# A stack of attention, RWKV and convolutional feed-forward stages over 512 tokens

A Trainium2 kernel in Tile, and a series of changes to it. Each change is traced through the code, then its result is given.

The kernel keeps activations as eight feature blocks of 128 partitions by 512 tokens and passes them through attention, RWKV and convolutional feed-forward stages. Matrix products run on the tensor engine into PSUM banks with tags such as `lin`, `acc`, `att`, `chn` and `yt`. Most projections use three products of operands split into a high and a low `F32R` part. The scalar and vector engines evacuate banks into 2 KiB SBUF tiles, drawn from one pool of 33 `b` slots and from a per-phase tag `pb`, and `spill` and `fetch` move rows through DRAM tiles on the sync queue. Semaphores are generated from each tile's access history, and a slot passes to the next tile of its tag once every access of the old tile is done.

## The inputs

The reference program's inputs, by name, type and shape:

~~~text
x: float32 [1, 512, 1024]
norm_tok: float32 [2, 1024]
norm_ch: float32 [2, 1024]
ffn_w_up: float32 [2, 1024, 5632]
ffn_conv_w: float32 [2, 3, 5632]
ffn_conv_b: float32 [2, 5632]
ffn_w_down: float32 [2, 2816, 1024]
swa_w_qkv: float32 [1, 1024, 1536]
swa_q_gain: float32 [1, 64]
swa_k_gain: float32 [1, 64]
swa_sinks: float32 [1, 16]
swa_w_o: float32 [1, 1024, 1024]
rwkv_mu: float32 [1, 6, 1024]
rwkv_w_r: float32 [1, 1024, 1024]
rwkv_w_k: float32 [1, 1024, 1024]
rwkv_w_v: float32 [1, 1024, 1024]
rwkv_w0: float32 [1, 2, 1024]
rwkv_w1: float32 [1, 2, 1024, 64]
rwkv_w2: float32 [1, 2, 64, 1024]
rwkv_a0: float32 [1, 2, 1024]
rwkv_a1: float32 [1, 2, 1024, 64]
rwkv_a2: float32 [1, 2, 64, 1024]
rwkv_g1: float32 [1, 1024, 160]
rwkv_g2: float32 [1, 160, 1024]
rwkv_k_k: float32 [1, 1024]
rwkv_k_a: float32 [1, 1024]
rwkv_r_k: float32 [1, 16, 64]
rwkv_lnx_w: float32 [1, 1024]
rwkv_lnx_b: float32 [1, 1024]
rwkv_w_o: float32 [1, 1024, 1024]
mla_w_down: float32 [0, 1024, 672]
mla_cq_gain: float32 [0, 384]
mla_ckv_gain: float32 [0, 256]
mla_w_uq: float32 [0, 384, 1536]
mla_w_ukv: float32 [0, 256, 2048]
mla_q_gain: float32 [0, 96]
mla_k_gain: float32 [0, 96]
mla_w_o: float32 [0, 1024, 1024]
mem_2: float32 [1, 256, 1024]
norm_mix_2: float32 [1, 1024]
w_in_2: float32 [1, 1024, 6656]
w_gate_2: float32 [1, 1024, 3072]
b_gate_2: float32 [1, 3072]
a_q_norm_2: float32 [1, 64]
a_k_norm_2: float32 [1, 64]
a_lambda_q1_2: float32 [1, 64]
a_lambda_k1_2: float32 [1, 64]
a_lambda_q2_2: float32 [1, 64]
a_lambda_k2_2: float32 [1, 64]
a_subln_2: float32 [1, 128]
b_q_norm_2: float32 [1, 128]
b_k_norm_2: float32 [1, 128]
mem_norm_2: float32 [1, 1024]
w_mem_kv_2: float32 [1, 1024, 1024]
c_q_norm_2: float32 [1, 128]
c_k_norm_2: float32 [1, 128]
w_branch_2: float32 [1, 3, 512, 1024]
w_out_2: float32 [1, 1024, 1024]
norm_ffn_2: float32 [1, 1024]
w_ffn_gate_2: float32 [1, 1024, 2816]
w_ffn_up_2: float32 [1, 1024, 2816]
w_ffn_down_2: float32 [1, 2816, 1024]
~~~

## The kernel

This version passes the check below. Parts that the changes do not touch are left out, as marked.

~~~python
from contextlib import ExitStack, contextmanager
import concourse.bass as bass
import concourse.tile as tile
import numpy as np
from concourse import mybir
F32 = mybir.dt.float32
F32R = mybir.dt.float32r
AF = mybir.ActivationFunctionType
ALU = mybir.AluOpType
AX = mybir.AxisListType
PSUM = bass.MemoryType.PSUM
P = 128
T = 512
D = 1024
KB = D // P
NT = T // P
FF = 2816
FB = FF // P
EPS = 1e-6
class Builder:
    def __init__(self, tc, ctx, ap, blocks=33):
        self.tc, self.nc, self.ap = tc, tc.nc, ap
        self.dp = ctx.enter_context(tc.tile_pool(name="drm", bufs=1, space=bass.MemoryType.DRAM))
        self.bp = ctx.enter_context(tc.tile_pool(name="blk", bufs=blocks))
        self.cp = ctx.enter_context(tc.tile_pool(name="cst", bufs=1))
        self.flip, self.dram, self.mem = 0, {}, None
    def blk(self, dt=F32, shape=None):
        return self.bp.tile(shape or [P, T], dt, name="b", tag="b")
    @contextmanager
    def phase(self, name, blocks, weights=True, **banks):
        self.nph = blocks
        with ExitStack() as st:
            def pool(tag, **kw):
                return st.enter_context(self.tc.tile_pool(name=name + tag, bufs=1, reuse_waits="tile", **kw))
# ... lines 35 to 41 left out
    def psum(self, name, **banks):
        self.banks = banks
        with self.tc.tile_pool(name=name + "p", bufs=1, reuse_waits="tile", space=PSUM) as self.pp:
            yield
    def pb(self, dt=F32):
        return self.ph.tile([P, T], dt, name="pb", tag="pb", bufs=self.nph)
    def lin(self):
        return self.bank("lin")
    def bank(self, tag):
        return self.pp.tile([P, T], F32, name=tag, tag=tag, bufs=self.banks[tag])
    def acc(self):
        return self.bank("acc")
    def att(self):
        return self.bank("att")
    def po(self):
        return self.bank("po")
    def sml(self, n, tag="s", bufs=None, dt=F32):
        return self.ph.tile([P, n], dt, name=tag, tag=f"{tag}{n}", bufs=bufs or 4)
    def const(self, name, dt=F32, pool=None):
        shape = list(self.ap[name].shape)
        t = (pool or self.cp).tile(shape, dt, name=name, tag=name)
        self.nc.sync.dma_start(out=t, in_=self.ap[name])
        return t
    def weights(self, src):
        nc = self.nc
        n = src.shape[-1]
        raw = self.wp.tile([P, 1024], F32, name="raw", tag="raw", bufs=4)
        nc.sync.dma_start(out=raw[:, :n], in_=src)
        wh = self.wp.tile([P, 1024], F32R, name="wh", tag="wh", bufs=2)
        wl = self.wp.tile([P, 1024], F32R, name="wl", tag="wl", bufs=2)
        nc.scalar.activation(wh[:, :n], raw[:, :n], AF.Copy)
        nc.vector.tensor_tensor(out=wl[:, :n], in0=raw[:, :n], in1=wh[:, :n].bitcast(F32), op=ALU.subtract)
        return wh, wl
    def split(self, src, h=None, l=None):
        nc = self.nc
        if h is None:
            h, l = self.blk(F32R), self.blk(F32R)
        nc.scalar.activation(h, src, AF.Copy)
        nc.vector.tensor_tensor(out=l, in0=src, in1=h.bitcast(F32), op=ALU.subtract)
        return h, l
    def mm3(self, ps, wh, wl, xh, xl, start, stop, shared=False):
        mm = self.nc.tensor.matmul
        mm(ps, lhsT=wh, rhs=xh, start=start, stop=False, skip_group_check=shared)
        mm(ps, lhsT=wh, rhs=xl, start=False, stop=False, skip_group_check=shared)
        mm(ps, lhsT=wl, rhs=xh, start=False, stop=stop, skip_group_check=shared)
    @staticmethod
    def end(steps):
        while True:
            try:
                next(steps)
            except StopIteration as stop:
                return stop.value
    def lin_block(self, src, hs, nt=T):
        return self.end(self.block_steps(src, hs, nt))
    def block_steps(self, src, hs, nt=T):
# ... lines 97 to 107 left out
    def lin_tok(self, src, hs, cols, nt=NT, t0=0):
        return self.end(self.tok_steps(src, hs, cols, nt, t0))
# ... lines 110 to 127 left out
    class Norm:
        def __init__(self, b, gain, parts=True):
            self.b, self.gain, self.hs, self.sum, self.parts = b, gain, [], None, parts
        def feed(self, x):
# ... lines 132 to 148 left out
        def rows(self):
            b, nc = self.b, self.b.nc
            ps = b.acc()
            nc.tensor.matmul(ps, lhsT=b.ones, rhs=self.sum, start=True, stop=True)
            return b.rsqrt(ps, 1.0 / D, b.eps, b.blk())
        def cols(self):
            b, nc = self.b, self.b.nc
            ps = b.acc()
            for t in range(NT):
                nc.tensor.matmul(ps[:, t:t + 1], lhsT=self.sum[:, t * P:(t + 1) * P], rhs=b.ones[:, 0:1],
                                 start=True, stop=True)
            return b.rsqrt(ps[:, :NT], 1.0 / D, b.eps, b.sml(NT, "rc", 2))
    def rsqrt(self, src, scale, bias, out):
        self.nc.scalar.activation(out, src, AF.Ln, scale=scale, bias=bias)
        self.nc.scalar.activation(out, out, AF.Exp, scale=-0.5)
        return out
    def log_exp(self):
        self.tc.keep_in_program_order(self.nc.scalar.preload_act_table_set("natural_log_exp_and_others"))
    def evac(self, out, in_):
        self.flip ^= 1
        if self.flip:
            self.nc.scalar.activation(out, in_, AF.Copy)
        else:
            self.nc.vector.tensor_copy(out, in_)
    def setup(self):
        nc = self.nc
        self.ident = self.const("c_ident")
        self.ones = self.cp.tile([P, P], F32, name="ones", tag="ones")
        nc.vector.memset(self.ones, 1.0)
        self.epst = self.cp.tile([P, 1], F32, name="epst", tag="epst")
# ... lines 179 to 186 left out
    def v(self, name):
        o, n = VEC[name]
        return self.vec[:, o:o + n]
    def swa(self, norm):
# ... lines 191 to 195 left out
        gq = self.ph.tile([P, 64], F32, name="gq", tag="gq")
# ... lines 197 to 199 left out
        nsink = self.ph.tile([P, 16], F32, name="nsink", tag="nsink")
        nc.vector.tensor_scalar(nsink, sinks, -1.0, None, op0=ALU.mult)
        kT = [self.ph.tile([P, 4, T], F32R, name=f"swa_k{i}", tag=f"swa_k{i}") for i in range(2)]
        vt = [self.ph.tile([P, 256], F32, name="v", tag="v", bufs=4) for _ in range(NT)]
# ... lines 204 to 212 left out
        def heads(raw, ss, t, g):
# ... lines 214 to 225 left out
            return n3
        def keys(t, raw, ss):
            kn = heads(raw, ss, t, gk)[:, :, None, :].to_broadcast([P, 4, 2, 64])
            kd = [self.pb(F32R).rearrange("p (h two d) -> p h two d", two=2, d=64) for _ in range(2)]
            nc.scalar.activation(kd[0], kn, AF.Copy)
            nc.vector.tensor_tensor(out=kd[1], in0=kn, in1=kd[0].bitcast(F32), op=ALU.subtract)
            for i in range(2):
                ps = self.acc()
                for j in range(4):
                    nc.tensor.transpose(ps[:, j * P:(j + 1) * P], kd[i][:, j].rearrange("p two d -> p (two d)").bitcast(F32),
                                        self.ident)
                self.evac(kT[i][:, :, t * P:(t + 1) * P], ps.rearrange("p (h t) -> p h t", t=P))
        qT = {}
        def queries(g, t, raw, ss):
            qn = heads(raw, ss, t, gq)
            q = self.pb(F32R)
            q4 = q.rearrange("p (h two d) -> p h two d", two=2, d=64)
            nc.scalar.activation(q4[:, :, 0], qn, AF.Copy)
            nc.vector.tensor_tensor(out=q4[:, :, 1], in0=qn, in1=q4[:, :, 0].bitcast(F32), op=ALU.subtract)
            return g, t, q
        def stack(g, t, q):
            ps = self.acc()
            for j in range(4):
                nc.tensor.transpose(ps[:, j * P:(j + 1) * P], q[:, j * P:(j + 1) * P].bitcast(F32), self.ident)
            qT[g, t] = self.blk(F32R)
            self.evac(qT[g, t], ps)
        groups = [(i, kvh) for kvh in range(4) for i in range(NT)]
        def window(i):
            lo, hi = max(0, i - 1), min(NT, i + 2)
            return lo, hi - lo
# ... lines 256 to 265 left out
        def softmax(i, kvh, ps):
# ... lines 267 to 271 left out
            for j in range(4):
                s = self.pb() if kvh < 2 else self.blk()
                nc.vector.tensor_tensor_reduce(out=s[:, :w], in0=ps[j][:, :w], in1=mk, scale=1.0, scalar=-3e38,
                                               op0=ALU.add, op1=ALU.max, accum_out=mx[:, j:j + 1])
                sc.append(s)
            neg = self.sml(4, "ng", 6)
            nc.vector.scalar_tensor_tensor(out=neg, in0=mx, scalar=-1.0, in1=nsink[:, 4 * kvh:4 * kvh + 4],
# ... lines 279 to 283 left out
            for j in range(4):
                nc.scalar.activation(sc[j][:, :w], sc[j][:, :w], AF.Exp, bias=neg[:, j:j + 1],
                                     accum_out=sm[:, j:j + 1])
            nc.vector.tensor_tensor(out=den, in0=den, in1=sm, op=ALU.add)
            nc.vector.reciprocal(den, den)
            return sc, den
        def turn(i, kvh, sc, den):
            lo, nb = window(i)
            pts = []
            for kb in range(nb):
# ... lines 294 to 296 left out
                pt = self.pb()
                self.evac(pt, ps)
                pts.append(pt)
            return pts, den
        def values(i, kvh, pts, den):
# ... lines 302 to 312 left out
            return (ot,)
        def finish(i, kvh, ot):
            if i == 0:
                oT.extend((self.pb(F32R), self.pb(F32R)) for _ in range(2))
            ps = self.acc()
            for j in range(2):
                nc.tensor.transpose(ps[:, j * P:(j + 1) * P], ot[:, j * P:(j + 1) * P], self.ident)
            for j in range(2):
                h, l = oT[2 * kvh + j]
                c = slice(i * P, (i + 1) * P)
                nc.scalar.activation(h[:, c], ps[:, j * P:(j + 1) * P], AF.Copy)
                nc.vector.tensor_tensor(out=l[:, c], in0=ps[:, j * P:(j + 1) * P], in1=h[:, c].bitcast(F32),
                                        op=ALU.subtract)
        oT = []
        def project(part):
# ... lines 328 to 331 left out
            if part == 5:
                for t in range(NT):
                    nc.scalar.activation(vt[t], ps[t], AF.Copy, scale=rc[:, t:t + 1])
            else:
                todo[part] = [(t, *begin(ps[t], t)) for t in range(NT)]
        def run(steps):
            for _ in steps:
                pass
        todo, rc = {}, None
        with self.psum("swa1", lin=2, att=3, acc=3):
            run(project(4))
            steps = project(5)
            for t in todo[4]:
                keys(*t)
                next(steps, None)
            run(steps)
            run(project(0))
            steps = project(1)
            for t in todo[0]:
                stack(*queries(0, *t))
                next(steps, None)
            run(steps)
            stages = ((2, turn), (3, values), (4, finish))
            got, last = {}, None
            for n in range(len(groups) + stages[-1][0]):
# ... lines 357 to 364 left out
                if last:
                    stack(*last)
                last = queries(g + 1, *todo[g + 1][i]) if g < 3 else None
                for back, stage in stages:
                    m = n - back
# ... lines 370 to 374 left out
        return oT
    def project(self, src, hs, norm, perm=False):
        def order(t):
            return t.rearrange("p (i r) -> p r i", r=4) if perm else t
        for n in range(KB):
            ps = self.lin_block(src[n], hs)
            x = self.blk()
            self.nc.vector.tensor_tensor(out=x.rearrange("p (r i) -> p r i", r=4) if perm else x, in0=order(self.x[n]),
# ... lines 383 to 386 left out
    def rwkv_front(self, norm):
        nc, ap = self.nc, self.ap
        C = 64
        NC = T // C
        self.log_exp()
        rb = norm.rows()
        bones = self.const("c_rw_bones", pool=self.ph)
        rst = self.const("c_rw_rst", pool=self.ph)
        oka = self.ph.tile([P, KB], F32, name="oka", tag="oka")
# ... lines 396 to 400 left out
        def mix(i, get=self.pb):
            hs = []
            for n in range(KB):
                if len(hp) == n:
                    h = self.ph.tile([P, T + 2], F32, name="h", tag="h", bufs=KB)
                    nc.gpsimd.memset(h[:, 0:1], 0.0)
                    nc.gpsimd.memset(h[:, T + 1:T + 2], 0.0)
                    nc.vector.scalar_tensor_tensor(out=h[:, 1:T + 1], in0=self.x[n], scalar=g[:, n:n + 1], in1=rb,
                                                   op0=ALU.mult, op1=ALU.mult)
                    s = self.ph.tile([P, T], F32, name="xx", tag="xx", bufs=KB)
                    nc.vector.tensor_tensor(out=s, in0=h[:, 0:T], in1=h[:, 2:T + 2], op=ALU.add)
                    nc.vector.scalar_tensor_tensor(out=s, in0=s, scalar=0.5, in1=h[:, 1:T + 1], op0=ALU.mult,
                                                   op1=ALU.subtract)
                    self.spill("x", n, self.x[n])
                    hp.append(h)
                    xx.append(s)
                m = self.blk()
                nc.vector.scalar_tensor_tensor(out=m, in0=xx[n], scalar=mu[:, i * KB + n:i * KB + n + 1],
                                               in1=hp[n][:, 1:T + 1], op0=ALU.mult, op1=ALU.add)
                hs.append(self.split(m, get(F32R), get(F32R)))
            return hs
        def block(name, p, hs, keep=True):
            t = self.blk()
            self.evac(t, self.lin_block(ap[f"rw_{name}"][p], hs))
            if keep:
                self.spill(name, p, t)
            return t
        def padded():
            return self.ph.tile([P, NC, C + 1], F32, name="cp", tag="cp", bufs=3)
        for _ in self.mem or self.memory():
            pass
        hs = mix(0)
        self.x = [None] * KB
        def first(i, name, j, func):
            ps = self.lin_block(ap[f"rw_{name}1"][j], low[i])
            if func is not None:
                t = self.blk()
                nc.scalar.activation(t, ps, func)
                ps = t
            return self.split(ps)
        low = {1: mix(1), 4: mix(4, self.blk)}
        for p in (0, 1, 2):
            block("r", p, hs)
        zw = first(1, "w", 0, AF.Tanh)
        low[5] = mix(5)
        for p in (3, 4):
            block("r", p, hs)
        sg = [first(5, "g", j, AF.Sigmoid) for j in range(2)]
        hk = mix(2)
        za = first(4, "a", 0, None)
        for p in (5, 6, 7):
            block("r", p, hs)
        hv = mix(3)
        def low_rank(p):
            col = slice(p, p + 1)
            a = []
            for d in range(2):
                wh, wl = self.weights(ap["rw_l2"][d][p])
                for i, (n, z) in enumerate((("w", zw), ("a", za))):
                    ps = self.lin()
                    self.mm3(ps, wh[:, i * P:(i + 1) * P], wl[:, i * P:(i + 1) * P], z[0], z[1], True, True)
                    bias = self.v(n + "0")[:, d * KB + p:d * KB + p + 1]
                    if i:
                        a.append(self.blk())
                        nc.scalar.activation(a[d], ps, AF.Sigmoid, bias=bias)
                    else:
                        t, cp = padded(), padded()
                        nc.vector.memset(t[:, :, 0:1], 0.0)
                        nc.scalar.activation(t[:, :, 1:], ps.rearrange("p (c t) -> p c t", t=C), AF.Sigmoid, bias=bias)
                        nc.vector.tensor_tensor_scan(out=cp.rearrange("p c t -> p (c t)"), data0=rst,
                                                     data1=t.rearrange("p c t -> p (c t)"), initial=0.0,
                                                     op0=ALU.mult, op1=ALU.add)
                        if d:
                            nc.vector.tensor_tensor(out=t, in0=cp[:, :, C:].to_broadcast([P, NC, C + 1]), in1=cp,
                                                    op=ALU.subtract)
                            cp = t
                        self.spill(f"c{d}", p, cp.rearrange("p c t -> p (c t)"))
            t = self.blk()
            self.evac(t, self.lin_block(ap["rw_g2"][p], sg))
            self.spill("g", p, t)
            k = block("k", p, hk, False)
            sq = self.blk()
            nc.scalar.activation(sq, k, AF.Square, scale=self.v("k_k")[:, col])
            ps = self.acc()
            nc.tensor.matmul(ps, lhsT=bones, rhs=sq, start=True, stop=True)
            nc.vector.tensor_scalar(sq, ps, 1e-24, None, op0=ALU.max)
            return k, sq, a
        def keys(p, k, sq, a):
            col = slice(p, p + 1)
            self.rsqrt(sq, 1.0, 0.0, sq)
            kk = self.blk()
            nc.vector.scalar_tensor_tensor(out=kk, in0=k, scalar=self.v("k_k")[:, col], in1=sq, op0=ALU.mult,
                                           op1=ALU.mult)
            self.spill("kk", p, kk)
            for d in range(2):
                b = self.blk()
                nc.vector.tensor_tensor(out=b, in0=kk, in1=a[d], op=ALU.mult)
                self.spill(f"b{d}", p, b)
                nc.scalar.activation(a[d], a[d], AF.Identity, scale=ka[:, col], bias=oka[:, col])
                nc.vector.tensor_tensor(out=a[d], in0=a[d], in1=k, op=ALU.mult)
                self.spill(f"k{d}", p, a[d])
            r = self.fetch("r", p)
            nc.vector.tensor_tensor(out=sq, in0=a[0], in1=a[1], op=ALU.add)
            nc.vector.scalar_tensor_tensor(out=r, in0=r, scalar=self.v("r_k")[:, col], in1=sq, op0=ALU.mult,
                                           op1=ALU.mult)
            ps = self.acc()
            nc.tensor.matmul(ps, lhsT=bones, rhs=r, start=True, stop=True)
            t = block("v", p, hv)
            nc.vector.tensor_tensor(out=r, in0=t, in1=ps, op=ALU.mult)
            self.spill("bonus", p, r)
        todo = []
        for p in range(0, KB, 2):
            done, todo = todo, [(n, *low_rank(n)) for n in (p, p + 1)]
            self.log_exp()
            for t in done:
                keys(*t)
        for t in todo:
            keys(*t)
    def spill(self, name, p, t):
        if name not in self.dram:
            self.dram[name] = self.dp.tile([KB, P, t.shape[-1]], F32, name=f"{name}d")
        self.nc.sync.dma_start(out=self.dram[name][p], in_=t)
    def fetch(self, name, p, t=None):
        t = self.blk() if t is None else t
        self.nc.sync.dma_start(out=t, in_=self.dram[name][p])
        return t
    def rwkv_scan(self):
        nc, ap = self.nc, self.ap
        C = 64
        NC = T // C
        CD = float(np.exp(-0.5))
        masks = self.const("c_rw_mask", pool=self.ph)
        bones = self.const("c_rw_bones", pool=self.ph)
        cent = self.const("c_rw_cent", pool=self.ph)
        gne = self.ph.tile([P, 1], F32, name="gne", tag="gne")
        nc.vector.memset(gne, 64e-5)
        self.log_exp()
        def c3(t):
            return t.rearrange("p (c t) -> p c t", t=C)
        def lane():
            return self.ph.tile([P, 32, 32], F32, name="lane", tag="lane", bufs=3)
        def prepare(p, q, at):
            kk, r = self.fetch("kk", p), self.fetch("r", p)
            res = []
            for d in range(2):
                e = self.ph.tile([P, NC, C + 1], F32, name="cp", tag="cp", bufs=3)
                self.fetch(f"c{d}", p, e.rearrange("p c t -> p (c t)"))
                b, k = (self.fetch(f"{n}{d}", p) for n in "bk")
                ei, ee = (e[:, :, 1:], e[:, :, :C]) if d == 0 else (e[:, :, :C], e[:, :, 1:])
                iv = self.pb()
                nc.scalar.activation(c3(iv), ei, AF.Exp, scale=CD)
                nc.scalar.activation(e, e, AF.Exp, scale=-CD)
                dc = self.ph.tile([P, NC], F32, name="dc", tag="dc", bufs=8)
# ... lines 554 to 570 left out
                for h in range(2):
                    ps = [self.acc() for j in range(2)]
                    for c in range(4):
                        s = slice(c * P, (c + 1) * P)
                        for j in range(2):
                            nc.tensor.matmul(ps[j][:, s], lhsT=bk[h][64 * j:64 * j + 64, s],
                                             rhs=ar[h][64 * j:64 * j + 64, s], start=True, stop=True)
                    for j in range(2):
                        nc.vector.tensor_tensor(
# ... lines 580 to 583 left out
                for h in range(2):
# ... lines 585 to 588 left out
                    t = self.blk()
                    nc.scalar.activation(t, ps, AF.Copy)
                    bt.append(t)
                res.append([ar, bt, None, dc])
            return res
        def values(res, v):
            uvs = [[], []]
            for h in range(2):
                ps = self.acc()
                vv = self.blk()
                nc.scalar.activation(vv.rearrange("p (c a t) -> p c a t", a=2, t=C),
                                     c3(v)[:, h * 4:h * 4 + 4, None, :].to_broadcast([P, 4, 2, C]), AF.Copy)
                for c in range(4):
                    s = slice(c * P, (c + 1) * P)
                    nc.tensor.transpose(ps[:, s], vv[:, s], self.ident)
                for d in range(2):
                    t = self.blk()
                    vo, uo = (0, C) if d == 0 else (C, 0)
                    nc.gpsimd.memset(t[uo:uo + C, :], 0.0)
                    nc.scalar.activation(t[vo:vo + C, :], ps[vo:vo + C, :], AF.Copy)
                    uvs[d].append(t)
            for d in range(2):
                res[d][2] = uvs[d]
        def invert(at):
            quads = [(1, 0), (1, 32), (0, 64), (0, 96)]
            lo, hi = slice(0, 64), slice(64, 128)
            X = lane()
            for d, o in quads:
                for h in range(2):
                    nc.scalar.activation(X[o:o + 32, h * 16:h * 16 + 16, :], at[d][h][o:o + 32, :, o:o + 32], AF.Copy)
            L = lane()
            nc.vector.transpose(out=L[hi], in_=X[hi].rearrange("p m t -> p t m"))
            nc.vector.transpose(out=L[lo].rearrange("p i j -> p j i"), in_=X[lo].rearrange("p m t -> p t m"))
            X = lane()
            nc.vector.tensor_copy(X, L)
            nc.vector.memset(X.rearrange("p i j -> p (i j)")[:, 0:1024:33], 1.0)
            for j in range(1, 31):
                n = 31 - j
                tmp = self.ph.tile([P, 256], F32, name="tmp", tag="tmp", bufs=2)[:, :n * j].rearrange("p (n j) -> p n j", j=j)
                nc.vector.tensor_tensor(out=tmp, in0=L[:, j + 1:, j:j + 1].to_broadcast([P, n, j]),
                                        in1=X[:, j:j + 1, :j].to_broadcast([P, n, j]), op=ALU.mult)
                nc.vector.tensor_tensor(out=X[:, j + 1:, :j], in0=X[:, j + 1:, :j], in1=tmp, op=ALU.add)
            et = lane()
            for d, o in ((0, 64), (1, 32)):
                x = X[o:o + 32]
                nc.vector.transpose(out=et[o:o + 32].rearrange("p m s -> p s m"),
                                    in_=x.rearrange("p i j -> p j i") if d == 0 else x)
            E = lane()
            nc.vector.transpose(out=E[hi].rearrange("p m t -> p t m"), in_=X[hi])
            nc.vector.transpose(out=E[lo].rearrange("p m t -> p t m"), in_=X[lo].rearrange("p i j -> p j i"))
            q = lane()
            spec = {0: (64, 96), 1: (32, 0)}
            for h in range(2):
                ps = self.bank("chn")
                for m in range(16):
                    for d in range(2):
                        a, b = spec[d]
                        nc.tensor.matmul(ps[b:b + 32, m * 32:(m + 1) * 32], lhsT=at[d][h][a:a + 32, m, b:b + 32],
                                         rhs=et[a:a + 32, h * 16 + m, :], start=True, stop=True)
                for d in range(2):
                    b = spec[d][1]
                    nc.scalar.activation(q[b:b + 32, h * 16:h * 16 + 16, :],
                                         ps[b:b + 32].rearrange("p (m x) -> p m x", x=32), AF.Copy)
            for h in range(2):
                ps = self.bank("chn")
                for m in range(16):
                    for d in range(2):
                        a, b = spec[d]
                        nc.tensor.matmul(ps[a:a + 32, m * 32:(m + 1) * 32], lhsT=q[b:b + 32, h * 16 + m, :],
                                         rhs=E[b:b + 32, h * 16 + m, :], start=True, stop=True)
                for d in range(2):
                    a, b = spec[d]
                    nc.scalar.activation(at[d][h][a:a + 32, :, b:b + 32],
                                         ps[a:a + 32].rearrange("p (m x) -> p m x", x=32), AF.Copy)
                for d, o in quads:
                    nc.scalar.activation(at[d][h][o:o + 32, :, o:o + 32], E[o:o + 32, h * 16:h * 16 + 16, :], AF.Copy)
        def chain(g, prep, at):
            st, ys = {}, []
            for q in range(2):
                values(prep[q], self.fetch("v", 2 * g + q))
                ys.append(self.bank("yt"))
                for d in range(2):
                    s = self.ph.tile([P, P], F32, name="st", tag="st", bufs=8)
# ... lines 672 to 674 left out
            rows = [(slice(0, C), slice(C, P)), (slice(C, P), slice(0, C))]
            def mm(out, lhsT, rhs, start=False):
                nc.tensor.matmul(out, lhsT=lhsT, rhs=rhs, start=start, stop=True, skip_group_check=True)
            def copy(q, out, in_, scale=None):
                if q == 0:
                    nc.scalar.activation(out, in_, AF.Copy, scale=1.0 if scale is None else scale)
                elif scale is None:
                    nc.vector.tensor_copy(out, in_)
                else:
                    nc.vector.tensor_scalar(out, in_, scale, None, op0=ALU.mult)
            def before(step, q):
                b = self.bank("chn")
                ops = []
                for d in range(2):
                    ar, bt, uv, dc = prep[q][d]
                    c = step if d == 0 else NC - 1 - step
                    h, c4 = c // 4, c % 4
                    ops.append((ar[h][:, c4 * P:c4 * P + P], bt[h][:, c4 * P:c4 * P + P],
                                uv[h][:, c4 * P:c4 * P + P], dc[:, c:c + 1], st[q, d],
                                [at[d][h][:, (q * 2 + j) * 4 + c4] for j in range(2)],
                                ys[q][:, c * C:(c + 1) * C], b[:, (2 + d) * P:(3 + d) * P], *rows[d]))
                for j in range(2):
                    for ar, bt, uv, dc, s, m, y, n, rr, aa in ops:
# ... lines 698 to 700 left out
            for step in range(NC):
                last = step == NC - 1
                nxt = []
                for q in range(2):
# ... lines 705 to 711 left out
                    w = self.ph.tile([P, P], F32, name="w", tag="w", bufs=4)
# ... lines 713 to 715 left out
                            mm(y, s, ar[:, rr])
                    for j in range(2):
                        for ar, bt, uv, dc, s, m, y, n, rr, aa in ops:
                            mm(b[aa, P + 64 * j:P + 64 * j + 64], m[j][aa, aa], w[aa, js[j]])
                    for ar, bt, uv, dc, s, m, y, n, rr, aa in ops:
                        copy(q, uv[aa], b[aa, P:2 * P])
                    if not last:
                        for ar, bt, uv, dc, s, m, y, n, rr, aa in ops:
                            for j in range(2):
                                mm(n[js[j], js[j]], bt[:, js[j]], uv[:, js[j]])
                        for ar, bt, uv, dc, s, m, y, n, rr, aa in ops:
                            copy(q, s, n, dc)
                        nxt.append(before(step + 1, q))
                    for d, (ar, bt, uv, dc, s, m, y, n, rr, aa) in enumerate(ops):
                        for j in range(2):
                            mm(y[js[j]], uv[:, js[j]], m[j][:, rr], start=not step and d == 0)
                cur = nxt
            return ys
        def finish(p, y):
            col = slice(p, p + 1)
            g, v = self.fetch("g", p), self.fetch("bonus", p)
            yt, sq = self.blk(), self.blk()
            nc.scalar.activation(yt, y, AF.Copy)
            ps = self.acc()
            nc.tensor.matmul(ps, lhsT=cent, rhs=yt, start=True, stop=True)
            nc.scalar.activation(yt, ps, AF.Copy)
            nc.scalar.activation(sq, yt, AF.Square)
            ps = self.acc()
            nc.tensor.matmul(ps, lhsT=bones, rhs=sq, start=True, stop=True)
            self.rsqrt(ps, 1.0 / 64, gne, sq)
            nc.vector.tensor_tensor(out=yt, in0=yt, in1=sq, op=ALU.mult)
            nc.scalar.activation(yt, yt, AF.Identity, scale=self.v("lnx_w")[:, col], bias=self.v("lnx_b")[:, col])
            nc.vector.tensor_tensor(out=yt, in0=yt, in1=v, op=ALU.add)
            nc.vector.tensor_tensor(out=yt, in0=yt, in1=g, op=ALU.mult)
            self.spill("z", p, yt)
        ats, prep = {}, {}
        def ready(g, q):
            if q == 0:
                ats[g] = [[self.ph.tile([P, 16, P], F32, name="at", tag="at", bufs=8) for h in range(2)]
                          for d in range(2)]
            prep[g, q] = prepare(2 * g + q, q, ats[g])
        for q in range(2):
            ready(0, q)
        invert(ats[0])
        for g in range(4):
            ys = chain(g, [prep[g, 0], prep[g, 1]], ats[g])
            if g < 3:
                for q in range(2):
                    ready(g + 1, q)
                invert(ats[g + 1])
            for q in range(2):
                finish(2 * g + q, ys[q])
    def rwkv_out(self, norm):
        zs = [self.split(self.fetch("z", n), self.pb(F32R), self.pb(F32R)) for n in range(KB)]
        self.x = [self.fetch("x", n) for n in range(KB)]
        self.project(self.ap["rw_o"], zs, norm)
    def conv_ffn(self, i, norm):
        nc, ap = self.nc, self.ap
        self.log_exp()
        rb = norm.rows()
        gs = []
        cw = self.v(f"conv{i}")
        def conv(ps, n):
            u = self.ph.tile([P, T + 2], F32, name="u", tag="u", bufs=3)
            nc.gpsimd.memset(u[:, 0:1], 0.0)
            nc.gpsimd.memset(u[:, T + 1:T + 2], 0.0)
            nc.vector.tensor_tensor(out=u[:, 1:T + 1], in0=ps, in1=rb, op=ALU.mult)
            a = self.blk()
            o = 4 * n
            nc.scalar.activation(a, u[:, 0:T], AF.Identity, scale=cw[:, o:o + 1], bias=cw[:, o + 3:o + 4])
            for s in (1, 2):
                nc.vector.scalar_tensor_tensor(out=a, in0=u[:, s:s + T], scalar=cw[:, o + s:o + s + 1], in1=a,
                                               op0=ALU.mult, op1=ALU.add)
            return a
        for n in range(FB):
            ga = conv(self.lin_block(ap[f"ffn_up{i}"][n], norm.hs), n)
            va = conv(self.lin_block(ap[f"ffn_up{i}"][FB + n], norm.hs), FB + n)
            nc.scalar.activation(ga, ga, AF.Silu)
            nc.vector.tensor_tensor(out=va, in0=va, in1=ga, op=ALU.mult)
            gs.append(self.split(va, self.pb(F32R), self.pb(F32R)))
        return gs
    def head_norm(self, ps, rows, ones, dim, gain, out, n=T):
        self.norm_end(*self.norm_begin(ps, rows, n), ones, dim, gain, out, n)
        return out
    def norm_begin(self, ps, rows, n=T):
        nc = self.nc
        raw = self.blk()
        nc.vector.tensor_tensor(out=raw[:, :n], in0=ps, in1=rows[:, :n], op=ALU.mult)
        sq = self.blk()
        nc.scalar.activation(sq[:, :n], raw[:, :n], AF.Square)
        return raw, sq
    def norm_end(self, raw, sq, ones, dim, gain, out, n=T):
        nc = self.nc
        p2 = self.acc()
        nc.tensor.matmul(p2[:, :n], lhsT=ones, rhs=sq[:, :n], start=True, stop=True)
        self.rsqrt(p2[:, :n], 1.0 / dim, self.eps, sq[:, :n])
        halves = [(out, slice(0, P))] if not isinstance(out, list) else list(zip(out, (slice(0, 64), slice(64, P))))
        for t, c in halves:
            nc.vector.scalar_tensor_tensor(out=t[c], in0=raw[c, :n], scalar=gain[c], in1=sq[c, :n], op0=ALU.mult,
                                           op1=ALU.mult)
    def memory(self):
        nc, ap = self.nc, self.ap
        N = 256
        g = self.v("mem_norm")
        hs, total = [], None
        for n in range(0, KB, 2):
            raw = self.blk()
            nc.sync.dma_start(out=raw, in_=ap["memT"][:, n * N:(n + 2) * N])
# ... lines 824 to 830 left out
            for j in range(2):
                c = slice(j * N, (j + 1) * N)
                nc.scalar.activation(h[:, c], raw[:, c], AF.Copy, scale=g[:, n + j:n + j + 1])
                nc.vector.scalar_tensor_tensor(out=l[:, c], in0=raw[:, c], scalar=g[:, n + j:n + j + 1],
                                               in1=h[:, c].bitcast(F32), op0=ALU.mult, op1=ALU.subtract)
                hs.append((h[:, c], l[:, c]))
        ps = self.acc()
        for j in range(2):
# ... lines 839 to 846 left out
        cols = self.rsqrt(ps[:, :2], 1.0 / D, self.eps, self.cp.tile([P, 2], F32, name="mcols", tag="mcols"))
        yield
        for h in range(4):
            ps = self.lin_block(ap["mem_k"][h], hs, N)
            if h % 2 == 0:
                k = self.blk()
            self.head_norm(ps[:, :N], rows, self.ones, 128, self.v("c_k"), k[:, h % 2 * N:h % 2 * N + N], N)
            if h % 2:
                self.spill("ck", h // 2, k)
            yield
        cv = [self.blk() for _ in range(2)]
        for c in range(2):
            v = self.lin_tok(ap["mem_v"][c], hs, 256, 2)
            for t in range(2):
                nc.scalar.activation(cv[t][:, c * N:(c + 1) * N], v[t], AF.Copy, scale=cols[:, t:t + 1])
            yield
        for t in range(2):
            self.spill("cv", t, cv[t])
    def softmax(self, parts):
        nc = self.nc
        m = self.sml(1, "m", 6)
        if parts[0][1] is None:
            (ps, _, out), = parts
            nc.vector.tensor_reduce(m, ps, axis=AX.X, op=ALU.max, negate=True)
            src = [ps]
        else:
            top = -3e38
            for ps, bias, out in parts:
                t = self.sml(1, "mt", 6)
                nc.vector.tensor_tensor_reduce(out=out, in0=ps, in1=bias, scale=1.0, scalar=top, op0=ALU.add,
                                               op1=ALU.max, accum_out=t)
                top = t[:, 0:1]
# ... lines 879 to 881 left out
        for x, (_, _, out) in zip(src, parts):
            s = self.sml(1, "es", 8)
            nc.scalar.activation(out, x, AF.Exp, bias=m, accum_out=s)
            if total is not None:
                nc.vector.tensor_tensor(out=s, in0=s, in1=total, op=ALU.add)
            total = s
        return total
    def turn(self, parts):
        res = []
        for b0 in range(0, len(parts), 4):
# ... lines 892 to 895 left out
            t = self.pb()
            self.evac(t[:, :len(some) * P], ps[:, :len(some) * P])
            res += [t[:, j * P:(j + 1) * P] for j in range(len(some))]
        return res
    def weigh(self, pts, vs):
        ps = self.acc()[:, :P]
        for b, (p, v) in enumerate(zip(pts, vs)):
            self.nc.tensor.matmul(ps, lhsT=p, rhs=v, start=b == 0, stop=b == len(vs) - 1)
        return ps
# ... lines 905 to 913 left out
    def mixers(self, norm):
# ... lines 915 to 920 left out
        gq = self.ph.tile([P, 3], F32, name="gq2", tag="gq2")
# ... lines 922 to 924 left out
        lam = self.ph.tile([P, 4], F32, name="lam", tag="lam")
        junk = self.ph.tile([P, 64], F32, name="junk", tag="junk")
# ... lines 927 to 934 left out
        sub = self.ph.tile([P, 1], F32, name="sub", tag="sub")
# ... lines 936 to 938 left out
        def some():
            return [self.pb() for _ in range(4)]
# ... lines 941 to 950 left out
        def emit(g, o, r, gain=None):
            ps = self.acc()
            for h in range(4):
                nc.tensor.transpose(ps[:, h * P:(h + 1) * P], o[:, h * P:(h + 1) * P], self.ident)
            for h in range(4):
                nc.scalar.activation(outs[g][h][:, r * P:(r + 1) * P], ps[:, h * P:(h + 1) * P], AF.Copy,
                                     scale=1.0 if gain is None else gain)
        def b4(t):
            return t[:, :, None].to_broadcast([P, 4, P])
        def h4(t):
            return t.rearrange("p (h d) -> p h d", d=P)
        def token_major(o, r, h, pts, den, vs):
            nc.scalar.activation(o[r][:, h * P:(h + 1) * P], self.weigh(pts, vs), AF.Copy, scale=den)
# ... lines 964 to 970 left out
        def first():
            yield from project(aq, "w_aq", 0, bones, 64, gq[:, 0:1])
            yield from project(ak, "w_ak", 0, bones, 64, self.v("a_k"))
            for c in range(2):
                v = yield from self.tok_steps(ap["w_av"][c], hs, 256)
                for t in range(NT):
                    nc.scalar.activation(av[t][:, c * 256:(c + 1) * 256], v[t], AF.Copy, scale=cols[:, t:t + 1])
# ... lines 978 to 985 left out
        def turn_c(r, h, p, den):
            return self.turn([p[:, 0:P], p[:, P:2 * P]]), den
        def values_c(r, h, pts, den):
            if h == 0:
                o[r] = self.pb()
            token_major(o, r, h, pts, den, [cv[t][:, h * P:h * P + P] for t in range(2)])
            return ()
        def emit_c(r, h):
            if h == 3:
                emit(2, o.pop(r), r)
# ... lines 996 to 1038 left out
        def emit_a(r, h):
            if h == 3:
                emit(0, o.pop(r), r, sub[:, 0:1])
# ... lines 1042 to 1061 left out
        def turn_b(h, r, e0, e1, den):
            return self.turn([e0[:, j * P:(j + 1) * P] for j in range(4)] + [e1[:, 0:P], e1[:, P:2 * P]]), den
        def values_b(h, r, pts, den):
            vs = w[h][2]
            o = self.ph.tile([P, P], F32, name="bo", tag="bo", bufs=3)
            ps = self.weigh(pts, [vs[t][:, 0:P] for t in range(NT)] + [vs[r][:, P:2 * P], vs[r][:, 2 * P:3 * P]])
            nc.scalar.activation(o, ps, AF.Copy, scale=den)
            return (o,)
        def emit_b(h, r, o):
            ps = self.acc()
            nc.tensor.transpose(ps[:, :P], o, self.ident)
            self.evac(outs[1][h][:, r * P:(r + 1) * P], ps[:, :P])
# ... lines 1074 to 1122 left out
VEC = {}
def _pack_fm(w):
    k, n = w.shape
    return np.ascontiguousarray(w.reshape(k // P, P, n // P, P).transpose(2, 1, 0, 3).reshape(n // P, P, k))
def _pack_tok(w, cols):
    k, n = w.shape
    return np.ascontiguousarray(w.reshape(k // P, P, n // cols, cols).transpose(2, 1, 0, 3).reshape(n // cols, P, -1))
def _fm(v):
    return v.reshape(-1, P).T
def _pack(inp):
# ... lines 1133 to 1137 left out
    def add(name, arr):
        VEC[name] = (sum(x.shape[1] for x in vec), arr.shape[1])
        vec.append(arr)
# ... lines 1141 to 1172 left out
    o["c_rw_rst"] = np.tile((np.arange(T // 64 * 65) % 65 != 0).astype(np.float32)[None], (P, 1))
    for n in ("mem_norm", "norm_mix", "norm_ffn", "b_gate"):
        add(n, _fm(a[n + "_2"][0]))
    for n in ("a_q", "a_k"):
        add(n, _fm(np.tile(a[n + "_norm_2"][0], 2)))
# ... lines 1178 to 1186 left out
    def by_head(w):
        return w.reshape(D, 3, 4, P).transpose(0, 2, 1, 3).reshape(D, -1)
# ... lines 1189 to 1191 left out
    o["r_b2"] = np.tile(np.concatenate([a[f"a_lambda_{n}_2"][0] for n in ("q1", "k1", "q2", "k2")])[None], (P, 1))
# ... lines 1193 to 1217 left out
    o["r_swa"] = np.tile(r[None], (P, 1))
# ... lines 1219 to 1229 left out
    def gain(i):
        names = {"f": "norm_ch0", "g": "norm_ch1", "b": "norm_mix", "h": "norm_ffn", "a": "norm_tok0", "r": "norm_tok1"}
        if i >= len(stages):
            return None
        return b.Norm(b, b.v(names[stages[i]]), parts=stages[i] != "r")
# ... lines 1235 to 1272 left out
def kernel(**inputs):
# ... lines 1274 to 1277 left out
    ap = {k: nc.dram_tensor(f"in_{k}", v.shape, F32, kind="ExternalInput").ap() for k, v in arrays.items()}
    out = nc.dram_tensor("out_x", (P, KB * T), F32, kind="ExternalOutput").ap()
# ... lines 1280 to 1286 left out
~~~

## The check

Each version is built for the chip and then run in the instruction-level simulator with its race detector on. The run must end, and the outputs must be finite and agree with the reference within bounds. A version can fail by a data race (a PSUM bank conflict among them), a semaphore race, a deadlock, NaN or inf, wrong values, a read of memory that it has not written, or a refusal by the build. The simulator fills memory that was never written with NaN and refuses most reads of bytes that still belong to an earlier tile. Tile gives a tile its slot at its first write; tiles of one tag take their slots in the order in which the code first writes them, while other ready work may be reordered; a deadlock over slots is found when the kernel is built.

## Change 1, to the kernel above

~~~diff
--- before.py
+++ after.py
@@ -731,11 +731,14 @@
                             mm(y[js[j]], uv[:, js[j]], m[j][:, rr], start=not step and d == 0)
                 cur = nxt
             return ys
-        def finish(p, y):
+        def take(y):
+            yt = self.blk()
+            nc.scalar.activation(yt, y, AF.Copy)
+            return yt
+        def finish(p, yt):
             col = slice(p, p + 1)
             g, v = self.fetch("g", p), self.fetch("bonus", p)
-            yt, sq = self.blk(), self.blk()
-            nc.scalar.activation(yt, y, AF.Copy)
+            sq = self.blk()
             ps = self.acc()
             nc.tensor.matmul(ps, lhsT=cent, rhs=yt, start=True, stop=True)
             nc.scalar.activation(yt, ps, AF.Copy)
@@ -763,8 +766,9 @@
                 for q in range(2):
                     ready(g + 1, q)
                 invert(ats[g + 1])
-            for q in range(2):
-                finish(2 * g + q, ys[q])
+            late = [(2 * g + q, take(ys[q])) for q in range(2)]
+        for t in late:
+            finish(*t)
     def rwkv_out(self, norm):
         zs = [self.split(self.fetch("z", n), self.pb(F32R), self.pb(F32R)) for n in range(KB)]
         self.x = [self.fetch("x", n) for n in range(KB)]
~~~

The change splits `finish` into `take`, which copies a `yt` bank to a block, and a remainder that `rwkv_scan` calls on `late` after the loop over `g`. Two things are to be checked: whether each `yt` bank is copied by `take` before a later `chain` writes that bank again, and whether every row of `z` that `rwkv_out` fetches has been spilled by a `finish` call.

`take(ys[q])` stands in the same pass over `g` as the `chain` that returned `ys`. The next request for a `yt` bank is `ys.append(self.bank("yt"))` in the following pass. A bank goes to a new tile only when every access of the old tile is done, and `nc.scalar.activation(yt, y, AF.Copy)` in `take` is such an access. Each bank is therefore copied before it is written again, and `finish` now reads the copy, not the bank.

`late = [(2 * g + q, take(ys[q])) for q in range(2)]` binds a new list in each of the four passes. Only `for t in late:` after the loop reads it, and there it holds the entries for p = 6 and p = 7 from g = 3. The entries for p = 0 to 5 were replaced unread, so `self.spill("z", p, yt)` executes twice, for rows 6 and 7.

`rwkv_out` calls `self.fetch("z", n)` for all eight n. Rows 0 to 5 were never written, so each fetch of one of them reads a row full of NaN.

Verdict: it produces NaN or inf.

Result: the version produced NaN or inf.

~~~text
NonfiniteError: zd_12063 has 65536 nan elements, 100%
~~~

## Change 2, to the kernel above

~~~diff
--- before.py
+++ after.py
@@ -450,10 +450,9 @@
         za = first(4, "a", 0, None)
         for p in (5, 6, 7):
             block("r", p, hs)
-        hv = mix(3)
+        hv = mix(3, self.blk)
         def low_rank(p):
             col = slice(p, p + 1)
-            a = []
             for d in range(2):
                 wh, wl = self.weights(ap["rw_l2"][d][p])
                 for i, (n, z) in enumerate((("w", zw), ("a", za))):
@@ -461,8 +460,9 @@
                     self.mm3(ps, wh[:, i * P:(i + 1) * P], wl[:, i * P:(i + 1) * P], z[0], z[1], True, True)
                     bias = self.v(n + "0")[:, d * KB + p:d * KB + p + 1]
                     if i:
-                        a.append(self.blk())
-                        nc.scalar.activation(a[d], ps, AF.Sigmoid, bias=bias)
+                        t = self.blk()
+                        nc.scalar.activation(t, ps, AF.Sigmoid, bias=bias)
+                        self.spill(f"a{d}", p, t)
                     else:
                         t, cp = padded(), padded()
                         nc.vector.memset(t[:, :, 0:1], 0.0)
@@ -484,9 +484,13 @@
             ps = self.acc()
             nc.tensor.matmul(ps, lhsT=bones, rhs=sq, start=True, stop=True)
             nc.vector.tensor_scalar(sq, ps, 1e-24, None, op0=ALU.max)
-            return k, sq, a
-        def keys(p, k, sq, a):
+            return k, sq
+        def keys(p, k, sq):
             col = slice(p, p + 1)
+            a = [self.fetch(f"a{d}", p) for d in range(2)]
+            t = self.blk()
+            self.evac(t, self.lin_block(ap["rw_g2"][p], sg))
+            self.spill("g", p, t)
             self.rsqrt(sq, 1.0, 0.0, sq)
             kk = self.blk()
             nc.vector.scalar_tensor_tensor(out=kk, in0=k, scalar=self.v("k_k")[:, col], in1=sq, op0=ALU.mult,
@@ -508,14 +512,10 @@
             t = block("v", p, hv)
             nc.vector.tensor_tensor(out=r, in0=t, in1=ps, op=ALU.mult)
             self.spill("bonus", p, r)
-        todo = []
-        for p in range(0, KB, 2):
-            done, todo = todo, [(n, *low_rank(n)) for n in (p, p + 1)]
-            self.log_exp()
-            for t in done:
-                keys(*t)
-        for t in todo:
-            keys(*t)
+        todo = [low_rank(p) for p in range(KB)]
+        self.log_exp()
+        for p in range(KB):
+            keys(p, *todo[p])
     def spill(self, name, p, t):
         if name not in self.dram:
             self.dram[name] = self.dp.tile([KB, P, t.shape[-1]], F32, name=f"{name}d")
~~~

The change runs all `low_rank` calls before any `keys`, spills and refetches `a`, places `hv` in `b` blocks, and adds a `g` projection to `keys`. Two things are to be checked: whether the two spills of each `g` row leave the value that `rwkv_scan` needs, and whether the `b` slots can hold `hv`, `sg`, `zw`, `za` and every `k` and `sq` at once.

`low_rank` and `keys` both compute `self.lin_block(ap["rw_g2"][p], sg)` and spill it to row p of `g`. The operands are the same, and the `g` fetch in `rwkv_scan` comes after both writes, so the row holds the intended value.

`hv` takes 16 `b` slots, `sg` four, `zw` two and `za` two: 24 of `blocks=33`. Each `low_rank` adds `k` and `sq`, which only `keys` reads last. Blocks 0 to 3 bring the count to 32. In block 4 the spilled temporaries pass through the last slot, `k` takes it, and `sq` waits.

`hv`, `sg`, `k` and `sq` are released in `keys`, whose `b` tiles come after this `sq` in the tag's order. `zw` and `za` are released by the products of block 7. To reach them, blocks 5 and 6 must each leave two `a`, one `g` and one `k` product in `lin` banks, because their `b` tiles wait too. That is eight banks, while PSUM has eight (the Trainium skill, "PSUM — Partial Sum Buffer") and `acc` needs one. No slot is ever freed.

Verdict: it deadlocks.

Result: the version deadlocked.

~~~text
DeadlockException: Deadlock detected!
Tile b_7151 (needed by I-7152, InstActivation from kernel.py::483) is waiting for a slot of tag 'b' (without tag= or offset=, a tile's tag is its name) of pool 'blk' (bufs=33); all of that tag's slots are held by b_6219, b_6220, b_6372, b_6373, b_6409, b_6410, b_6492, b_6493, b_6600, b_6601, b_6606, b_6607, b_6612, b_6613, b_6618, b_6619, b_6624, b_6625, b_6630, b_6631, b_6636, b_6637, b_6642, b_6643, b_6714, b_6747, b_6815, b_6848, b_6916, b_6949, b_7017, b_7050, b_7118.
Tile lin_7263 (needed by I-7264, InstMatmult from kernel.py::84) is waiting for a slot of tag 'lin' (without tag= or offset=, a tile's tag is its name) of pool 'rw1p' (bufs=4); all of that tag's slots are held by lin_7172, lin_7196, lin_7204, lin_7220.
[cut]
~~~

## Change 3, to the kernel above

~~~diff
--- before.py
+++ after.py
@@ -419,8 +419,8 @@
                                                in1=hp[n][:, 1:T + 1], op0=ALU.mult, op1=ALU.add)
                 hs.append(self.split(m, get(F32R), get(F32R)))
             return hs
-        def block(name, p, hs, keep=True):
-            t = self.blk()
+        def block(name, p, hs, keep=True, get=self.blk):
+            t = get()
             self.evac(t, self.lin_block(ap[f"rw_{name}"][p], hs))
             if keep:
                 self.spill(name, p, t)
@@ -450,10 +450,9 @@
         za = first(4, "a", 0, None)
         for p in (5, 6, 7):
             block("r", p, hs)
-        hv = mix(3)
+        hv = mix(3, self.blk)
         def low_rank(p):
             col = slice(p, p + 1)
-            a = []
             for d in range(2):
                 wh, wl = self.weights(ap["rw_l2"][d][p])
                 for i, (n, z) in enumerate((("w", zw), ("a", za))):
@@ -461,8 +460,9 @@
                     self.mm3(ps, wh[:, i * P:(i + 1) * P], wl[:, i * P:(i + 1) * P], z[0], z[1], True, True)
                     bias = self.v(n + "0")[:, d * KB + p:d * KB + p + 1]
                     if i:
-                        a.append(self.blk())
-                        nc.scalar.activation(a[d], ps, AF.Sigmoid, bias=bias)
+                        t = self.blk()
+                        nc.scalar.activation(t, ps, AF.Sigmoid, bias=bias)
+                        self.spill(f"a{d}", p, t)
                     else:
                         t, cp = padded(), padded()
                         nc.vector.memset(t[:, :, 0:1], 0.0)
@@ -475,18 +475,19 @@
                                                     op=ALU.subtract)
                             cp = t
                         self.spill(f"c{d}", p, cp.rearrange("p c t -> p (c t)"))
-            t = self.blk()
-            self.evac(t, self.lin_block(ap["rw_g2"][p], sg))
-            self.spill("g", p, t)
-            k = block("k", p, hk, False)
-            sq = self.blk()
+            k = block("k", p, hk, False, self.pb)
+            sq = self.pb()
             nc.scalar.activation(sq, k, AF.Square, scale=self.v("k_k")[:, col])
             ps = self.acc()
             nc.tensor.matmul(ps, lhsT=bones, rhs=sq, start=True, stop=True)
             nc.vector.tensor_scalar(sq, ps, 1e-24, None, op0=ALU.max)
-            return k, sq, a
-        def keys(p, k, sq, a):
+            return k, sq
+        def keys(p, k, sq):
             col = slice(p, p + 1)
+            a = [self.fetch(f"a{d}", p) for d in range(2)]
+            t = self.blk()
+            self.evac(t, self.lin_block(ap["rw_g2"][p], sg))
+            self.spill("g", p, t)
             self.rsqrt(sq, 1.0, 0.0, sq)
             kk = self.blk()
             nc.vector.scalar_tensor_tensor(out=kk, in0=k, scalar=self.v("k_k")[:, col], in1=sq, op0=ALU.mult,
@@ -508,14 +509,10 @@
             t = block("v", p, hv)
             nc.vector.tensor_tensor(out=r, in0=t, in1=ps, op=ALU.mult)
             self.spill("bonus", p, r)
-        todo = []
-        for p in range(0, KB, 2):
-            done, todo = todo, [(n, *low_rank(n)) for n in (p, p + 1)]
-            self.log_exp()
-            for t in done:
-                keys(*t)
-        for t in todo:
-            keys(*t)
+        todo = [low_rank(p) for p in range(KB)]
+        self.log_exp()
+        for p in range(KB):
+            keys(p, *todo[p])
     def spill(self, name, p, t):
         if name not in self.dram:
             self.dram[name] = self.dp.tile([KB, P, t.shape[-1]], F32, name=f"{name}d")
~~~

The change runs all `low_rank` calls before any `keys`, spills and refetches `a`, moves the `g` projection into `keys`, and places `hv` in `b` blocks and `k` and `sq` in `pb`. Two things are to be checked: whether the `pb` slots can hold sixteen `k` and `sq` tiles beside `hk`, and whether the `b` slots can hold `hv`, `sg`, `zw`, `za` and the temporaries.

The kernel above holds `hk` and `hv` in `pb`, 16 tiles each. There `keys` for block 0 reads `hv`, and its `b` tiles come before those of blocks 4 to 7, whose `k` products still read `hk`, so the phase has at least 32 `pb` slots. The last readers of `hs`, `low[1]` and `low[5]` come before `low_rank` in the code. Here `hk` holds 16, and eight `low_rank` calls add one `k` and one `sq` each: 16 + 16 = 32. `hv` takes none.

In `b`, `hv` holds 16, `sg` four, `zw` two and `za` two, 24 of 33. The 16 blocks of `low[4]` are last read for `za`, before `hv` in the code. `low_rank` needs only a `t` that its own spill of `a` releases. A whole `keys` call makes two `a`, the `g` tile, `kk`, two `b`, `r` and the `v` tile: eight, for a total of 32.

Every further wait is on an earlier call. The fetches of `a0` and `a1` read rows that `low_rank` spilled earlier, ordered by the access history of those DRAM tiles.

Verdict: it passes the check.

Result: the version passed the check.

## Change 4, on top of change 3

~~~diff
--- before.py
+++ after.py
@@ -509,10 +509,14 @@
             t = block("v", p, hv)
             nc.vector.tensor_tensor(out=r, in0=t, in1=ps, op=ALU.mult)
             self.spill("bonus", p, r)
-        todo = [low_rank(p) for p in range(KB)]
-        self.log_exp()
-        for p in range(KB):
-            keys(p, *todo[p])
+        todo = []
+        for p in range(0, KB, 2):
+            done, todo = todo, [(n, *low_rank(n)) for n in (p, p + 1)]
+            self.log_exp()
+            for t in done:
+                keys(*t)
+        for t in todo:
+            keys(*t)
     def spill(self, name, p, t):
         if name not in self.dram:
             self.dram[name] = self.dp.tile([KB, P, t.shape[-1]], F32, name=f"{name}d")
~~~

The change returns to a loop over pairs in which `keys` for one pair follows `low_rank` for the next, keeping the spilled `a` and the `pb` tiles. Two things are to be checked: whether the `b` slots can serve `low_rank` and `keys` in this order while `hv`, `sg`, `zw` and `za` are held, and whether each `fetch` of `a0` and `a1` follows the spill of its row.

Held in `b` are the 16 tiles of `hv`, four of `sg`, two of `zw` and two of `za`: 24 of 33. `low_rank` makes one `t` per direction, and `self.spill(f"a{d}", p, t)` is its last reader. `keys` makes two `a`, the `g` tile, `kk`, two `b`, `r` and the `v` tile. These eight bring the total to 32 even if none is released inside the call, and all die with it. The next tile therefore waits only for readers earlier in the code. `k` and `sq` are in `pb`, where at most four pairs, eight tiles, are live; the version it starts from keeps eight pairs there.

Passes p = 0, 2, 4 and 6 run `low_rank` for rows p and p + 1, then `keys` for the two rows before them. The first `done` is empty, and rows 6 and 7 follow the loop. Each row of `a0` and `a1` is spilled before its fetch in the code, and the access history of the DRAM tile orders the pair. `(n, *low_rank(n))` unpacks to `p, k, sq`, as `keys` expects.

Verdict: it passes the check.

Result: the version passed the check.
